# A change to a kernel

A Trainium2 kernel in Tile. Each change is traced through the code before it is run; then its result is given, and at the end why.

## The inputs

From the reference program:

~~~python
D_MODEL = 1024
BATCH = 1
SEQ = 1024
DEPTH = 1
GRID_W = 64
CTX_LEN = 256
FF_HALF = 2816
F_GROUPS = 4
F_GROUP_DIM = 128
F_WIDTH = F_GROUPS * F_GROUP_DIM
M_HEADS = 4
M_HEAD_DIM = 256
M_WIDTH = M_HEADS * M_HEAD_DIM
CONV_K = 3
CHUNK = 128
N_ADA = 9
EPS = 1e-6
COL_F = 0
COL_Q = COL_F + F_WIDTH
COL_K = COL_Q + M_WIDTH
COL_V = COL_K + M_WIDTH
COL_O = COL_V + M_WIDTH
COL_GATES = COL_O + M_WIDTH
COL_BR = COL_GATES + 4 * M_HEADS
IN_WIDTH = COL_BR + 2 * D_MODEL
kernel_name = "hybrid_fourier_mlstm_dit_layer"
_drawn_inputs = setup_inputs
def setup_inputs(seed: int = 0) -> dict:
    key = jax.random.key(seed)
    ks = jax.random.split(key, 20)
    nrm = lambda k, shape, s: jax.random.normal(k, shape, jnp.float32) * s
    D = D_MODEL
    b_in = nrm(ks[10], (DEPTH, IN_WIDTH), 0.02)
    f_bias = jnp.linspace(3.0, 6.0, M_HEADS, dtype=jnp.float32)
    b_in = b_in.at[:, COL_GATES + M_HEADS:COL_GATES + 2 * M_HEADS].add(f_bias)
    b_in = b_in.at[:, COL_GATES + 3 * M_HEADS:COL_GATES + 4 * M_HEADS].add(f_bias)
    return {
        "x": nrm(ks[0], (BATCH, SEQ, D), 1.0),
        "c": nrm(ks[1], (BATCH, D), 1.0),
        "ctx": nrm(ks[2], (BATCH, CTX_LEN, D), 1.0),
        "c_ctx": nrm(ks[3], (D,), 1.0),
        "w_ada": nrm(ks[4], (DEPTH, D, N_ADA * D), D ** -0.5),
        "b_ada": nrm(ks[5], (DEPTH, N_ADA * D), 0.02),
        "norm_g": 1.0 + nrm(ks[6], (DEPTH, 6, D), 0.05),
        "w13_a": nrm(ks[7], (DEPTH, D, 2 * FF_HALF), D ** -0.5),
        "w2_a": nrm(ks[8], (DEPTH, FF_HALF, D), FF_HALF ** -0.5),
        "w_in": nrm(ks[9], (DEPTH, D, IN_WIDTH), D ** -0.5),
        "b_in": b_in,
        "conv_w": nrm(ks[11], (DEPTH, CONV_K, 2 * M_WIDTH), CONV_K ** -0.5),
        "conv_b": nrm(ks[12], (DEPTH, 2 * M_WIDTH), 0.02),
        "head_g": 1.0 + nrm(ks[13], (DEPTH, M_WIDTH), 0.05),
        "w_four": nrm(ks[14], (DEPTH, F_WIDTH, D), F_WIDTH ** -0.5),
        "w_mproj": nrm(ks[15], (DEPTH, M_WIDTH, D), M_WIDTH ** -0.5),
        "w_out": nrm(ks[16], (DEPTH, D, D), D ** -0.5),
        "w13_b": nrm(ks[17], (DEPTH, D, 2 * FF_HALF), D ** -0.5),
        "w2_b": nrm(ks[18], (DEPTH, FF_HALF, D), FF_HALF ** -0.5),
    }
def setup_inputs(seed=0):
    import zlib
    import numpy as np
    out = dict(_drawn_inputs(seed))
    spreads = {}
    factors = {'ctx': 3.633, 'conv_b': 8.0, 'head_g': 3.81}
    for name, (base, spread) in spreads.items():
        noise = np.random.default_rng([zlib.crc32(name.encode()), seed]).standard_normal(out[name].shape)
        drawn = base * np.exp(spread * noise) if base else spread * noise
        out[name] = __import__('jax').numpy.asarray(drawn.astype(out[name].dtype))
    for name, factor in factors.items():
        out[name] = (out[name] * factor).astype(out[name].dtype)
    return out
~~~

## The kernel

This version passes the check below. Parts that the changes do not touch are left out, as marked.

~~~python
import math
from collections import deque
from contextlib import ExitStack
import numpy as np
import concourse.bass as bass
import concourse.tile as tile
from concourse import mybir
F32 = mybir.dt.float32
F32R = mybir.dt.float32r
AF = mybir.ActivationFunctionType
ALU = mybir.AluOpType
P = 128
D = 1024
ND = D // P
SEQ = 1024
CTX = 256
TB = 512
NB = SEQ // TB
FF = 2816
NF = FF // P
HEADS = 4
DH = 256
NCH = SEQ // P
NCC = CTX // P
EPS = 1e-6
C_Q, C_K, C_V, C_O, C_G, C_BR = 512, 1536, 2560, 3584, 4608, 4624
SLOT = 514
NEG = -1.0e30
class Kernel:
    def __init__(self, tc, es, a, out):
        self.tc, self.nc, self.a, self.out = tc, tc.nc, a, out
        pool = lambda name, **kw: es.enter_context(tc.tile_pool(name=name, bufs=1, **kw))
        self.sb = pool("sb")
        self.ps = pool("ps", space=bass.MemoryType.PSUM)
        self.dr = pool("dr", space=bass.MemoryType.DRAM)
        self.n = 0
        self.bg = deque()
        self.rate = 1.0
        self.credit = 0.0
    def tick(self):
        self.credit = min(self.credit + self.rate, 8.0)
        while self.bg and self.credit >= 1.0:
            try:
                next(self.bg[0])
                self.credit -= 1.0
            except StopIteration:
                self.bg.popleft()
    def drain(self):
        while self.bg:
            for _ in self.bg.popleft():
                pass
    def later(self, *gens, rate=1.0):
        self.bg.extend(gens)
        self.rate = rate
    def name(self, s):
        self.n += 1
        return f"{s}_{self.n}"
    def const(self, shape, name, dt=F32):
        return self.sb.tile(shape, dt, tag=name, name=name)
    SLOTS = {"u": 16, "g": 36, "st": 4, "m": 4, "o": 8, "t": 4, "rb": 2, "acc": 1, "ld": 2, "wa": 2}
    def slot(self, tag, dt=F32, shape=None):
        t = self.sb.tile([P, SLOT], dt, tag=tag, bufs=self.SLOTS[tag], name=self.name(tag))
        return t if shape is None else t[:, :shape]
    def s512(self, tag, dt=F32):
        return self.slot(tag, dt)[:, :TB]
    def mm(self):
        return self.ps.tile([P, TB], F32, tag="mm", bufs=4, name=self.name("mm"))
    def aux(self, tag="aux"):
        return self.ps.tile([P, TB], F32, tag=tag, bufs=2, name=self.name(tag))
    def gslot(self, f):
        return self.s512("g" if f < 18 else "st" if f < 20 else "m", F32R)
    def scratch(self, shape, name):
        return self.dr.tile(shape, F32, tag=name, name=name)
    def small(self, shape, name, bufs=2, dt=F32):
        return self.sb.tile(shape, dt, tag=name, bufs=bufs, name=self.name(name))
    def wunit(self, src):
# ... lines 77 to 81 left out
        raw = self.sb.tile([P, 1024], F32, tag="wr", bufs=3, name=self.name("wr"))
        hi = self.sb.tile([P, 1024], F32R, tag="wh", bufs=3, name=self.name("wh"))
        lo = self.sb.tile([P, 1024], F32R, tag="wl", bufs=3, name=self.name("wl"))
# ... lines 85 to 91 left out
        return hv, lv
    def split_act(self, hi, lo, src):
        self.nc.scalar.copy(hi, src)
        self.nc.vector.tensor_tensor(lo, src, hi.bitcast(F32), op=ALU.subtract)
    def mm3(self, out, st, mv, first, last):
        sh, sl = st
        mh, ml = mv
        mul = self.nc.tensor.matmul
        mul(out, sh, mh, start=first, stop=False)
        mul(out, sh, ml, start=False, stop=False)
        mul(out, sl, mh, start=False, stop=last)
    def setup(self):
        nc, a = self.nc, self.a
        self.ident = self.const([P, P], "ident")
        nc.scalar.dma_start(self.ident, a["ident"])
        self.ones = self.const([P, 1], "ones")
        nc.vector.memset(self.ones, 1.0)
        self.mhalf = self.const([P, 16], "mhalf")
        nc.gpsimd.memset(self.mhalf, -0.5)
        def rows(parts, n, name, eng):
            t = self.s512("ld")
            r0 = 0
            for src in parts:
                src = src.rearrange("(r c) -> r c", c=P)
                r = src.shape[0]
                eng.dma_start(t[r0 : r0 + r, :P], src)
                r0 += r
            pt = self.aux()
            nc.tensor.transpose(pt[:, :n], t[:n, :P], self.ident[:n, :n])
            col = self.const([P, n], name)
            nc.vector.tensor_copy(col, pt[:, :n])
            return col
        flat = lambda x: x.rearrange("a b -> (a b)")
        ca = rows([a["c"][0], a["c_ctx"], flat(a["norm_g"][0])], 64, "ca", nc.sync)
        self.norm_g = ca[:, 16:64]
        self.sc = self.const([P, ND, 2], "sc")
        nc.scalar.activation(self.sc[:, :, 0], ca[:, 0:8], AF.Silu)
        nc.scalar.activation(self.sc[:, :, 1], ca[:, 8:16], AF.Silu)
        self.rows = rows
        self.ada = [self.const([P, 72], "ada_l"), self.const([P, 40], "ada_c")]
        self.sgl = {}
        self.b_ada = rows([a["b_ada"][0]], 72, "cb", nc.gpsimd)
        self.sch = self.const([P, ND, 2], "sch", F32R)
        self.scl = self.const([P, ND, 2], "scl", F32R)
        self.split_act(self.sch, self.scl, self.sc)
    def setup_rest(self):
        nc, a = self.nc, self.a
        flat = lambda x: x.rearrange("a b -> (a b)")
        rows = self.rows
        b = a["b_in"][0]
        self.prm = rows(
            [flat(a["conv_w"][0]), a["conv_b"][0], a["head_g"][0], b[C_Q:C_V], b[C_O:C_G], b[C_BR:]],
            112, "cc", nc.gpsimd)
        self.hp = self.const([P, 112], "hp")
        nc.vector.tensor_scalar_mul(self.hp, self.prm, 0.5)
        self.cv = self.const([P, 4, 16], "cv")
        pv = self.prm[:, :64].rearrange("p (i t) -> p i t", t=16)
        nc.vector.tensor_scalar_mul(self.cv[:, :, 0:8], pv[:, :, 0:8], 0.5)
        nc.vector.tensor_scalar_mul(self.cv[:, :, 8:16], pv[:, :, 8:16], 1.0 / 32.0)
        self.gb = self.const([100, 1], "gb")
        nc.gpsimd.memset(self.gb, 0.0)
        for r, c in ((0, 4), (32, 12), (64, 0), (96, 8)):
            nc.gpsimd.dma_start(self.gb[r : r + 4, :], b[C_G + c : C_G + c + 4].unsqueeze(1))
        self.zero36 = self.const([36, P], "zero36")
        nc.gpsimd.memset(self.zero36, 0.0)
        self.mask = self.const([P, 2, P], "mask")
        nc.gpsimd.dma_start(self.mask, a["mask"])
    def ada_first(self):
        nc = self.nc
        w = self.a["w_ada"][0]
        for hf in range(2):
            for ch in (1, 0):
                c0 = ch * D + hf * TB
                pt = self.mm()
                for k in range(ND):
                    t, wh, wl = self.s512("g"), self.s512("m", F32R), self.s512("m", F32R)
                    nc.sync.dma_start(t, w[k * P : (k + 1) * P, c0 : c0 + TB])
                    self.split_act(wh, wl, t)
                    self.mm3(pt[:2, :], (self.sch[:, k, :], self.scl[:, k, :]), (wh, wl), k == 0, k == ND - 1)
                row = self.s512("t")
                nc.scalar.copy(row[:2, :], pt[:2, :])
                pc = self.aux()
                for d in range(4):
                    nc.tensor.transpose(pc[:, 2 * d : 2 * d + 2], row[:2, d * P : (d + 1) * P], self.ident[:2, :2])
                j = slice(ch * 8 + hf * 4, ch * 8 + hf * 4 + 4)
                pv = pc[:, :8].rearrange("p (d s) -> p d s", s=2)
                for s in (1, 0):
                    nc.vector.tensor_tensor(self.ada[s][:, j], pv[:, :, s], self.b_ada[:, j], op=ALU.add)
            yield hf
    def ada_rest(self, streams, chunks):
        nc = self.nc
        w = self.a["w_ada"][0]
        for ch in chunks:
            for hf in range(2):
                acc = {s: self.s512("o") for s in streams}
                for k in range(ND):
                    t = self.s512("wa")
                    nc.sync.dma_start(t, w[k * P : (k + 1) * P, ch * D + hf * TB : ch * D + (hf + 1) * TB])
                    yield
                    for s in streams:
                        if k == 0:
                            nc.vector.tensor_scalar_mul(acc[s], t, self.sc[:, k, s : s + 1])
                        else:
                            nc.vector.scalar_tensor_tensor(acc[s], t, self.sc[:, k, s : s + 1], acc[s],
                                                           op0=ALU.mult, op1=ALU.add)
                for s in streams:
                    pt = self.aux()
                    for d in range(4):
                        nc.tensor.matmul(pt[:, d : d + 1], acc[s][:, d * P : (d + 1) * P], self.ones,
                                         start=True, stop=True)
                    c = slice(ch * 8 + hf * 4, ch * 8 + hf * 4 + 4)
                    nc.vector.tensor_tensor(self.ada[s][:, c], pt[:, :4], self.b_ada[:, c], op=ALU.add)
    def pre(self, s, i, halves=(0, 1)):
        nc = self.nc
        key = ("pre", s, i)
        if key not in self.sgl:
            self.sgl[key] = self.const([P, ND], f"pre{s}{i}")
        t = self.sgl[key]
        ada, g = self.ada[s], self.norm_g
        o, n = 4 * halves[0], 4 * len(halves)
        nc.vector.scalar_tensor_tensor(
            t[:, o : o + n], ada[:, (3 * i + 1) * 8 + o : (3 * i + 1) * 8 + o + n], 1.0,
            g[:, 2 * i * 8 + o : 2 * i * 8 + o + n], op0=ALU.add, op1=ALU.mult)
        return t, ada[:, 3 * i * 8 : 3 * i * 8 + 8]
    def post(self, s, i):
        nc = self.nc
        t = self.const([P, ND], f"post{s}{i}")
        nc.vector.scalar_tensor_tensor(
            t, self.ada[s][:, (3 * i + 2) * 8 : (3 * i + 3) * 8], 1.0 if i == 1 else 0.5,
            self.norm_g[:, (2 * i + 1) * 8 : (2 * i + 2) * 8], op0=ALU.mult, op1=ALU.mult)
        return t
    def rstd_of(self, ssq, n, width, name=None):
        nc = self.nc
        t = self.small([P, 16], "rs_t", bufs=4)
        nc.vector.tensor_scalar(t[:, :n], ssq, 1.0 / width, EPS, op0=ALU.mult, op1=ALU.add)
        r = self.const([P, n], name) if name else self.small([P, 16], "rs_r", bufs=4)[:, :n]
        nc.gpsimd.tensor_tensor(r, t[:, :n], self.mhalf[:, :n], op=ALU.pow)
        return r
    def rows_bcast(self, rstd, n):
        pt = self.aux()
        for j in range(n):
            self.nc.tensor.matmul(pt[:, j * P : (j + 1) * P], rstd[:, j : j + 1].to_broadcast([P, P]), self.ident,
                                  start=True, stop=True)
        return pt[:, : n * P]
    def sumsq(self, tiles, T, out, name=None):
        nc = self.nc
        acc = self.slot("acc")[:, :T]
        for d in range(ND):
            if d == 0:
                nc.scalar.activation(acc, tiles[d], AF.Square)
            else:
                sq = self.slot("t")[:, :T]
                nc.scalar.activation(sq, tiles[d], AF.Square)
                nc.vector.tensor_tensor(acc, acc, sq, op=ALU.add)
            yield
        n = T // P
        pt = self.aux()
        for j in range(n):
            nc.tensor.matmul(pt[:, j : j + 1], acc[:, j * P : (j + 1) * P], self.ones, start=True, stop=True)
        out.append(self.rstd_of(pt[:, :n], n, D, name))
    def load_x(self, src, T, name, out, keep=None):
        nc = self.nc
        n = T // P
        xT = self.scratch([D, T], f"xT_{name}")
        ssq = self.small([P, 16], "x_ssq")
        tiles = []
        for j0 in range(0, n, 2):
            xs = {}
            for j in range(2):
                for hf in range(2):
                    x = xs[j, hf] = self.s512("st")
                    r = (j0 + j) * P
                    (nc.scalar if keep else nc.sync).dma_start(x, src[r : r + P, hf * TB : (hf + 1) * TB])
                    junk = self.s512("t")
                    q = 2 * (j0 + j) + hf
                    nc.scalar.activation(junk, x, AF.Square, accum_out=ssq[:, q : q + 1])
                yield
            for d0 in range(0, ND, 2):
                pt = self.aux("qc" if d0 % 4 else "aux")
                for i in range(2):
                    for j in range(2):
                        o = i * 256 + j * P
                        c = ((d0 + i) % 4) * P
                        nc.tensor.transpose(pt[:, o : o + P], xs[j, d0 // 4][:, c : c + P], self.ident)
                o = self.s512(keep or "m")
                nc.scalar.copy(o, pt)
                ov = o.rearrange("p (i t) -> p i t", i=2)
                nc.gpsimd.dma_start(
                    xT[d0 * P : (d0 + 2) * P, j0 * P : (j0 + 2) * P].rearrange("(i p) t -> p i t", p=P), ov)
                tiles += [ov[:, 0, :], ov[:, 1, :]]
                yield
        tot = self.small([P, 16], "x_tot")
        sv = ssq[:, : 2 * n].rearrange("p (j h) -> p j h", h=2)
        nc.vector.tensor_tensor(tot[:, :n], sv[:, :, 0], sv[:, :, 1], op=ALU.add)
        out += [xT, self.rstd_of(tot[:, :n], n, D, f"rx_{name}"), tiles]
    def prenorm(self, tiles, rstd, T, s, i, u, stages=None):
        nc = self.nc
        hi, lo = u
        pt = self.rows_bcast(rstd[0], T // P)
        rb = self.slot("rb")[:, :T]
        nc.scalar.copy(rb, pt)
        if stages is None:
            sc, sh = self.pre(s, i)
        for d in range(ND):
            if stages is not None and d % 4 == 0:
                hf = next(stages)
                sc, sh = self.pre(s, i, (hf,))
            x = tiles(d)
            yield
            t = self.slot("t")[:, :T]
            nc.vector.scalar_tensor_tensor(t, x, sc[:, d : d + 1], rb, op0=ALU.mult, op1=ALU.mult)
            nc.scalar.activation(hi[d], t, AF.Identity, bias=sh[:, d : d + 1])
            nc.vector.scalar_tensor_tensor(lo[d], t, sh[:, d : d + 1], hi[d].bitcast(F32),
                                           op0=ALU.add, op1=ALU.subtract)
    def reload(self, scr, T, c0=0):
        def f(d):
            t = self.slot("ld")[:, :T]
            self.nc.gpsimd.dma_start(t, scr[d * P : (d + 1) * P, c0 : c0 + T])
            return t
        return f
    def new_u(self, tag="u"):
        hs = [self.s512(tag, F32R) for _ in range(ND)]
        ls = [self.s512(tag, F32R) for _ in range(ND)]
        return hs, ls
    def ffn_in(self, w13, uh, ul):
        nc = self.nc
        w = w13.rearrange("(k p) c -> p k c", p=P)
        g = []
        for f in range(NF):
            ab = []
            for col in (f * P, FF + f * P):
                ww = self.wunit(w[:, :, col : col + P])
                pt = self.mm()
                for k in range(ND):
                    self.mm3(pt, (ww[0][:, k, :], ww[1][:, k, :]), (uh[k], ul[k]), k == 0, k == ND - 1)
                ab.append(pt)
            sil = self.s512("t")
            nc.scalar.activation(sil, ab[0], AF.Silu)
            nc.vector.tensor_tensor(sil, ab[1], sil, op=ALU.mult)
            gh, gl = self.gslot(f), self.gslot(f)
            self.split_act(gh, gl, sil)
            g.append((gh, gl))
        return g
    def proj_out(self, w2, g):
        w = w2.rearrange("(k p) c -> p k c", p=P)
        nk = w.shape[1]
        res = []
        for dp in range(ND // 2):
            pd = [self.mm(), self.mm()]
            for k0 in range(0, nk, 4):
                wh, wl = self.wunit(w[:, k0 : min(k0 + 4, nk), dp * 256 : (dp + 1) * 256])
                for kk in range(wh.shape[1]):
                    k = k0 + kk
                    for j in range(2):
                        c = slice(j * P, (j + 1) * P)
                        self.mm3(pd[j], (wh[:, kk, c], wl[:, kk, c]), g[k], k == 0, k == nk - 1)
            for j in range(2):
                o = self.s512("o")
                self.nc.scalar.copy(o, pd[j])
                res.append(o)
        return res
    def gain(self, s, i):
        if ("post", s, i) not in self.sgl:
            self.sgl["post", s, i] = self.post(s, i)
        return self.sgl["post", s, i]
    def residual(self, o, T, s, i, base, scr=None, c0=0, r=None, name=None):
        nc = self.nc
        q = []
        yield from self.sumsq(o, T, q)
        sg = self.gain(s, i)
        pt = self.rows_bcast(q[0], T // P)
        rb = self.slot("rb")[:, :T]
        nc.scalar.copy(rb, pt)
        for d in range(ND):
            b = base(d)
            yield
            nc.vector.tensor_tensor(o[d], o[d], rb, op=ALU.mult)
            nc.vector.scalar_tensor_tensor(o[d], o[d], sg[:, d : d + 1], b, op0=ALU.mult, op1=ALU.add)
            if scr is not None:
                nc.gpsimd.dma_start(scr[d * P : (d + 1) * P, c0 : c0 + T], o[d])
        if r is not None:
            yield from self.sumsq(o, T, r, name)
    def ffn_ctx_in(self, w13, uh, ul):
        nc = self.nc
        w = w13.rearrange("(k p) c -> p k c", p=P)
        g = []
        for c in range(6):
            wid = 512 if c < 5 else 256
            if c < 5:
                halves = [[self.mm(), self.mm()], [self.mm(), self.mm()]]
            else:
                halves = [[self.mm(), self.mm()]]
            for k0 in range(0, ND, 2):
                cols = [h * FF + c * 512 for h in range(2)]
                wk = w[:, k0 : k0 + 2, :]
                if c < 5:
                    units = [wk[:, :, o : o + 512] for o in cols]
                else:
                    units = [[wk[:, :, o : o + 256] for o in cols]]
                for h, src in enumerate(units):
                    ww = self.wunit(src)
                    for kk in range(2):
                        k = k0 + kk
                        for tt in range(2):
                            s = slice(tt * P, (tt + 1) * P)
                            self.mm3(halves[h][tt], (uh[k][:, s], ul[k][:, s]), (ww[0][:, kk, :], ww[1][:, kk, :]),
                                     k == 0, k == ND - 1)
            gt = []
            for tt in range(2):
                pa = halves[0][tt][:, :wid]
                pb = halves[1][tt][:, :wid] if c < 5 else halves[0][tt][:, 256:512]
                sil = self.s512("t")
                nc.scalar.activation(sil[:, :wid], pa, AF.Silu)
                nc.vector.tensor_tensor(sil[:, :wid], pb, sil[:, :wid], op=ALU.mult)
                gt.append(sil)
            for f2 in range(wid // 256):
                pt = self.aux()
                for i in range(2):
                    for tt in range(2):
                        o = i * 256 + tt * P
                        s = (2 * f2 + i) * P
                        nc.tensor.transpose(pt[:, o : o + P], gt[tt][:, s : s + P], self.ident)
                gh, gl = self.s512("g", F32R), self.s512("g", F32R)
                self.split_act(gh, gl, pt)
                for i in range(2):
                    g.append((gh[:, i * 256 : (i + 1) * 256], gl[:, i * 256 : (i + 1) * 256]))
        return g
    def ffn_ctx_out(self, w2, g):
        nc = self.nc
        w = w2.rearrange("(k p) c -> p k c", p=P)
        pd = [[self.mm(), self.mm()], [self.mm(), self.mm()]]
        for k in range(NF):
            wh, wl = self.wunit(w[:, k : k + 1, :])
            for tt in range(2):
                s = slice(tt * P, (tt + 1) * P)
                for h in range(2):
                    c = slice(h * TB, (h + 1) * TB)
                    self.mm3(pd[tt][h], (g[k][0][:, s], g[k][1][:, s]), (wh[:, 0, c], wl[:, 0, c]),
                             k == 0, k == NF - 1)
        ssq = self.small([P, 16], "x_ssq")
        os = []
        for tt in range(2):
            for h in range(2):
                o = self.s512("o")
                nc.vector.tensor_copy(o, pd[tt][h])
                junk = self.s512("t")
                nc.scalar.activation(junk, o, AF.Square, accum_out=ssq[:, 2 * tt + h : 2 * tt + h + 1])
                os.append(o)
        return os, ssq
    def ctx_residual(self, os, ssq, base, scr, r):
        nc = self.nc
        tot = self.small([P, 16], "x_tot")
        sv = ssq[:, :4].rearrange("p (j h) -> p j h", h=2)
        nc.vector.tensor_tensor(tot[:, :2], sv[:, :, 0], sv[:, :, 1], op=ALU.add)
        rstd = self.rstd_of(tot[:, :2], 2, D)
        for tt in range(2):
            for h in range(2):
                nc.vector.tensor_scalar_mul(os[2 * tt + h], os[2 * tt + h], rstd[:, tt : tt + 1])
            yield
        sg = self.gain(1, 0)
        res = []
        for d in range(ND):
            pt = self.aux()
            for tt in range(2):
                c = (d % 4) * P
                nc.tensor.transpose(pt[:, tt * P : (tt + 1) * P], os[2 * tt + d // 4][:, c : c + P], self.ident)
            b = base(d)
            yield
            o = self.slot("o")[:, :CTX]
            nc.vector.scalar_tensor_tensor(o, pt[:, :CTX], sg[:, d : d + 1], b, op0=ALU.mult, op1=ALU.add)
            nc.gpsimd.dma_start(scr[d * P : (d + 1) * P, :], o)
            res.append(o)
        yield from self.sumsq(res, CTX, r, "rc1")
    def conv(self, xs, T, ct, out):
        nc = self.nc
        w = lambda i: self.cv[:, i, ct : ct + 1]
        t = self.slot("t")[:, :T]
        nc.vector.tensor_scalar(t, xs[:, 1 : T + 1], w(1), w(3), op0=ALU.mult, op1=ALU.add)
        nc.vector.scalar_tensor_tensor(t, xs[:, 0:T], w(0), t, op0=ALU.mult, op1=ALU.add)
        nc.vector.scalar_tensor_tensor(t, xs[:, 2 : T + 2], w(2), t, op0=ALU.mult, op1=ALU.add)
        th = self.slot("t")[:, :T]
        nc.scalar.activation(th, t, AF.Tanh, scale=1.0 if ct < 8 else 16.0)
        nc.vector.scalar_tensor_tensor(out, th, 1.0, t, op0=ALU.add, op1=ALU.mult)
    def tok_major(self, wcol, stat, ntt, sinks):
        w = self.a["w_in"][0].rearrange("(k p) c -> p k c", p=P)
        ps = [self.mm() for _ in range(ntt)]
        for k0 in range(0, ND, 2):
            ww = self.wunit(w[:, k0 : k0 + 2, wcol : wcol + 512])
            for kk in range(2):
                k = k0 + kk
                for tt in range(ntt):
                    self.mm3(ps[tt], stat(k, tt), (ww[0][:, kk, :], ww[1][:, kk, :]), k == 0, k == ND - 1)
        for tt in range(ntt):
            sinks(tt, ps[tt])
    def bias_row(self, col):
        t = self.s512("rb")
        self.nc.gpsimd.dma_start(t, self.a["b_in"][0][col : col + 512].unsqueeze(0).to_broadcast([P, 512]))
        return t
    def v_sink(self, v, nchunk, base, brow):
        nc = self.nc
        def sink(tt, pt):
            c = base + tt
            for i in range(2):
                t = v[i][c // 2][:, (c % 2) * 257 : (c % 2) * 257 + 257]
                nc.vector.tensor_tensor(t[:, :256], pt[:, i * 256 : (i + 1) * 256], brow[:, i * 256 : (i + 1) * 256],
                                        op=ALU.add)
                nc.gpsimd.memset(t[:, 256:257], 1.0)
        return sink
    def gate_weights(self):
        nc = self.nc
        raw = self.sb.tile([P, 1024], F32, tag="wr", bufs=3, name=self.name("wr"))
        hi = self.sb.tile([P, 1024], F32R, tag="wh", bufs=3, name=self.name("wh"))
        lo = self.sb.tile([P, 1024], F32R, tag="wl", bufs=3, name=self.name("wl"))
        src = self.small([P, ND, 16], "wg", bufs=1)
        w = self.a["w_in"][0].rearrange("(k p) c -> p k c", p=P)
        nc.gpsimd.dma_start(src, w[:, :, C_G : C_G + 16])
        rv, hv, lv = (t[:, :800].rearrange("p (k c) -> p k c", k=ND) for t in (raw, hi, lo))
        nc.gpsimd.memset(raw[:, :800], 0.0)
        for r, c in ((0, 4), (32, 12), (64, 0), (96, 8)):
            nc.vector.tensor_copy(rv[:, :, r : r + 4], src[:, :, c : c + 4])
        nc.scalar.copy(hv, rv)
        nc.vector.tensor_tensor(lv, rv, hv.bitcast(F32), op=ALU.subtract)
        return hv, lv
    def gate_rows(self, psums, T, m0, full, nm):
        nc = self.nc
        R = 36
        n = T // P
        NC = n * len(psums)
        sm = lambda k: self.const([R, k], self.name("gr"))
        dirs = ((slice(0, 4), 1), (slice(32, 36), -1))
        bl, cml, mm, mi, ml, dec = (self.small([R, 9], f"gr{i}", bufs=1) for i in range(6))
        for t in (bl, cml, mm, mi, ml):
            nc.gpsimd.memset(t, 0.0)
# ... lines 525 to 527 left out
        for hb, ps in enumerate(psums):
# ... lines 529 to 570 left out
        nc.vector.tensor_tensor(ml[:, :NC], mi[:, :NC], cml[:, :NC], op=ALU.max)
        mo = self.const([R, 1], f"mo_{nm}")
        nc.gpsimd.memset(mo, 0.0)
        nc.vector.tensor_copy(mo[f], mm[f, NC : NC + 1])
# ... lines 575 to 579 left out
        nc.gpsimd.dma_start(ds[4:8, :], dec[32:36, :NC])
        db = self.const([P, 8, NC], f"db_{nm}")
        nc.gpsimd.dma_start(db, ds.unsqueeze(0).to_broadcast([P, 8, NC]))
        nq = 4 if full else 1
        cols = self.const([P, nq, NC, 8], f"cols_{nm}")
        for hb, (b, r, cm, e) in enumerate(halves):
            v3 = lambda t: t.rearrange("p (c t) -> p c t", t=P)
            bc = lambda t: t[:, hb * n : (hb + 1) * n].unsqueeze(2).to_broadcast([R, n, P])
            qs = []
            wk = self.slot("u")[:R, :T]
            nc.vector.tensor_tensor(v3(wk), v3(r), bc(ml), op=ALU.subtract)
            nc.scalar.activation(wk, wk, AF.Exp)
            qs.append(wk)
            if full:
                M = cm
                nc.vector.tensor_tensor(v3(M), v3(cm), bc(mi), op=ALU.max)
# ... lines 596 to 600 left out
                qs += [e, b, M]
            for q, t in enumerate(qs):
                pt = self.aux()
                for j in range(n):
# ... lines 605 to 608 left out
        return cols, rs, db, mo
    def state_step(self, ktok, vaug, wk, dec, C, new):
        nc = self.nc
        kw = self.small([P, DH], "kw")
        nc.scalar.activation(kw, ktok, AF.Copy, scale=wk)
        for i in range(2):
            pt = self.aux()
            nc.tensor.matmul(pt[:, :257], kw[:, i * P : (i + 1) * P], vaug, start=True, stop=True)
            s = slice(i * 257, (i + 1) * 257)
            if C is None:
                nc.vector.tensor_copy(new[:, s], pt[:, :257])
            else:
                nc.vector.scalar_tensor_tensor(new[:, s], C[:, s], dec, pt[:, :257], op0=ALU.mult, op1=ALU.add)
    def ctx_project(self, u):
        nc = self.nc
        uh, ul = u
        stat = lambda k, tt: (uh[k][:, tt * P : (tt + 1) * P], ul[k][:, tt * P : (tt + 1) * P])
        gw = self.gate_weights()
        pg = self.mm()
        for k in range(ND):
            self.mm3(pg[:100, :CTX], (gw[0][:, k, :], gw[1][:, k, :]), (uh[k], ul[k]), k == 0, k == ND - 1)
        gates = self.gate_rows([pg], CTX, None, False, "c")
        kt = [self.slot("u") for _ in range(HEADS)]
        va = [self.slot("o") for _ in range(HEADS)]
        for c in range(2):
            raw = [None, None]
            def sink(tt, pt):
                raw[tt] = self.s512("u")
                nc.scalar.copy(raw[tt], pt)
            self.tok_major(C_K + c * 512, stat, 2, sink)
            for f in range(4):
                ct = 4 * c + f
                pt = self.aux()
                for tt in range(2):
                    nc.tensor.transpose(pt[:, tt * P : (tt + 1) * P], raw[tt][:, f * P : (f + 1) * P], self.ident)
                xs = self.slot("wa")
                nc.gpsimd.memset(xs[:, 0:1], 0.0)
                nc.gpsimd.memset(xs[:, CTX + 1 : CTX + 2], 0.0)
                nc.scalar.activation(xs[:, 1 : CTX + 1], pt[:, :CTX], AF.Identity, bias=self.prm[:, 80 + ct : 81 + ct])
                kf = self.slot("ld")[:, :CTX]
                self.conv(xs, CTX, 8 + ct, kf)
                pt = self.aux()
                for tt in range(2):
                    nc.tensor.transpose(pt[:, tt * P : (tt + 1) * P], kf[:, tt * P : (tt + 1) * P], self.ident)
                h, i = ct // 2, ct % 2
                dst = kt[h][:, :512].rearrange("p (c d) -> p c d", c=2)[:, :, i * P : (i + 1) * P]
                nc.vector.tensor_copy(dst, pt[:, :256].rearrange("p (c d) -> p c d", c=2))
        for c in range(2):
            br = self.bias_row(C_V + c * 512)
            self.tok_major(C_V + c * 512, stat, 2, self.v_sink([[va[2 * c]], [va[2 * c + 1]]], 2, 0, br))
        cols, rs, db, mo = gates
        self.cst = self.scratch([HEADS * 2, P, SLOT], "cst")
        for h in range(HEADS):
            for d in range(2):
                C = None
                i = d * 4 + h
                for c in ((0, 1), (1, 0))[d]:
                    N = C if C is not None else self.slot("st")
                    self.state_step(kt[h][:, c * 256 : (c + 1) * 256], va[h][:, c * 257 : (c + 1) * 257],
                                    cols[:, 0, c, i : i + 1], db[:, i, c : c + 1], C, N)
                    C = N
                nc.gpsimd.dma_start(self.cst[h * 2 + d], C)
        self.m0 = mo
    def feat_major(self, col, u2, sink):
        w = self.a["w_in"][0].rearrange("(k p) c -> p k c", p=P)
        ww = self.wunit(w[:, :, col : col + P])
        ps = [self.mm() for _ in range(NB)]
        for b in range(NB):
            for k in range(ND):
                self.mm3(ps[b], (ww[0][:, k, :], ww[1][:, k, :]), (u2[b][0][k], u2[b][1][k]), k == 0, k == ND - 1)
        sink(ps)
    def gate_proj(self, col, pc, scr, r, u2):
        nc = self.nc
        def sink(ps):
            for b in range(NB):
                t = self.s512("t")
                nc.scalar.activation(t, ps[b], AF.Tanh, bias=self.hp[:, pc : pc + 1], scale=0.5)
                nc.gpsimd.dma_start(scr[r * P : (r + 1) * P, b * TB : (b + 1) * TB], t)
        self.feat_major(col, u2, sink)
    def qk_proj(self, ct, u2):
        nc = self.nc
        outs = [self.s512("u") for _ in range(NB)]
        def sink(ps):
            xs = [self.slot("wa") for _ in range(NB)]
            bias = self.prm[:, 72 + ct : 73 + ct]
            ev = lambda o, i: nc.scalar.activation(o, i, AF.Identity, bias=bias)
            nc.gpsimd.memset(xs[0][:, 0:1], 0.0)
            nc.gpsimd.memset(xs[1][:, TB + 1 : TB + 2], 0.0)
            ev(xs[0][:, 1 : TB + 1], ps[0])
            ev(xs[1][:, 1 : TB + 1], ps[1])
            nc.vector.tensor_copy(xs[1][:, 0:1], xs[0][:, TB : TB + 1])
            nc.vector.tensor_copy(xs[0][:, TB + 1 : TB + 2], xs[1][:, 1:2])
            for b in range(NB):
                self.conv(xs[b], TB, ct, outs[b])
        self.feat_major(C_Q + ct * P, u2, sink)
        return outs
    def mlstm_head(self, h, q, k, v, gates):
        nc = self.nc
        cols, rs, db, _ = gates
        at = lambda t, i, c: t[i][c // 4][:, (c % 4) * P : (c % 4 + 1) * P]
# ... lines 709 to 720 left out
        st = []
# ... lines 722 to 730 left out
        for c in range(NCH):
            rv = rs.rearrange("(d h) t -> d h t", d=2)[:, h, c * P : (c + 1) * P]
            A, B = self.s512("m"), self.s512("m")
            W = A[:, :256].rearrange("p (d s) -> p d s", d=2)
            nc.sync.dma_start(W, rv.unsqueeze(0).to_broadcast([P, 2, P]))
            SW = A[:, 256:512].rearrange("p (d s) -> p d s", d=2)
# ... lines 737 to 740 left out
            S = self.aux()
# ... lines 742 to 786 left out
            nc.gpsimd.dma_start(dst, hT)
    def fourier_cols(self, u2):
        nc = self.nc
        kc = self.s512("rb")
        nc.sync.dma_start(kc[:, :256], self.a["dft64"])
        self.z1 = [self.scratch([SEQ, 512], f"z1_{i}") for i in range(2)]
        br = self.bias_row(0)
        for b in range(NB):
            def sink(tt, pt):
                z = self.s512("t")
                nc.vector.tensor_tensor(z, pt, br, op=ALU.add)
                for i in range(2):
                    po = self.aux()
                    nc.tensor.matmul(po, kc[:, i * P : (i + 1) * P], z, start=True, stop=True)
                    o = self.s512("t")
                    nc.scalar.copy(o, po)
                    r0 = b * TB + tt * P
                    nc.gpsimd.dma_start(self.z1[i][r0 : r0 + P, :], o)
            self.tok_major(0, lambda k, tt: (u2[b][0][k][:, tt * P : (tt + 1) * P], u2[b][1][k][:, tt * P : (tt + 1) * P]),
                           4, sink)
    def fourier_rest(self):
# ... lines 808 to 812 left out
        for j in range(8):
# ... lines 814 to 818 left out
            Y = [self.s512("acc"), self.s512("t")]
# ... lines 820 to 885 left out
    def store_out(self, hs, b):
        nc = self.nc
        for j in range(TB // P):
            for hf in range(2):
                pt = self.aux()
                for i in range(4):
                    nc.tensor.transpose(pt[:, i * P : (i + 1) * P], hs[hf * 4 + i][:, j * P : (j + 1) * P], self.ident)
                o = self.s512("t")
                (nc.scalar.copy if hf else nc.vector.tensor_copy)(o, pt)
                r = b * TB + j * P
                nc.gpsimd.dma_start(self.out[0, r : r + P, hf * TB : (hf + 1) * TB], o)
                yield
    def run(self):
        nc, a = self.nc, self.a
        w13, w2 = a["w13_a"][0], a["w2_a"][0]
        x = a["x"][0]
        block = lambda t, b: t[b * TB : (b + 1) * TB, :]
        xc = []
        lx = self.load_x(a["ctx"][0], CTX, "c", xc, keep="o")
        self.setup()
        for _ in lx:
            pass
        us = [self.slot("u", F32R) for _ in range(ND)]
        uc = [u[:, :CTX] for u in us], [u[:, CTX : 2 * CTX] for u in us]
        for _ in self.prenorm(lambda d: xc[2][d], xc[1:], CTX, 1, 0, uc, self.ada_first()):
            pass
        self.setup_rest()
        xl = [[], []]
        self.later(*[self.load_x(block(x, b), TB, str(b), xl[b]) for b in range(NB)], self.ada_rest([0, 1], [2]),
                   rate=1.0)
        self.credit = -6.0
        g = self.ffn_ctx_in(w13, *uc)
        nxt = self.new_u()
        self.later(self.prenorm(self.reload(xl[0][0], TB), xl[0][1:], TB, 0, 0, nxt), rate=1.0)
        os, ssq = self.ffn_ctx_out(w2, g)
        self.drain()
        self.h1c = self.scratch([D, CTX], "h1c")
        self.h1 = self.scratch([D, SEQ], "h1")
        rc1, r1 = [], [[], []]
        self.later(self.ctx_residual(os, ssq, self.reload(xc[0], CTX), self.h1c, rc1), self.ada_rest([0, 1], [3, 4]),
                   rate=1.5)
        for b in range(NB):
            u = nxt
            g = self.ffn_in(w13, *u)
            self.drain()
            if b == 0:
                nxt = self.new_u()
                self.later(self.prenorm(self.reload(xl[1][0], TB), xl[1][1:], TB, 0, 0, nxt), rate=0.5)
            else:
                us = [self.slot("u", F32R) for _ in range(ND)]
                uc = [t[:, :CTX] for t in us], [t[:, CTX : 2 * CTX] for t in us]
                self.later(self.prenorm(self.reload(self.h1c, CTX), rc1, CTX, 1, 1, uc), rate=0.5)
            o = self.proj_out(w2, g)
            self.drain()
            res = self.residual(o, TB, 0, 0, self.reload(xl[b][0], TB), self.h1, b * TB, r1[b], f"r1_{b}")
            if b == 0:
                self.later(res, self.ada_rest([0], [5, 6, 7, 8]), rate=2.0)
            else:
                self.later(res, rate=2.0)
        u2 = [self.new_u("g") for _ in range(NB)]
        for b in range(NB):
            self.later(self.prenorm(self.reload(self.h1, TB, b * TB), r1[b], TB, 0, 1, u2[b]), rate=2.0)
        self.ctx_project(uc)
        self.drain()
        gw = self.gate_weights()
        pg = [self.mm() for _ in range(NB)]
        for b in range(NB):
            for k in range(ND):
                self.mm3(pg[b][:100, :], (gw[0][:, k, :], gw[1][:, k, :]), (u2[b][0][k], u2[b][1][k]),
                         k == 0, k == ND - 1)
        gates = self.gate_rows(pg, TB, self.m0, True, "l")
        self.fourier_cols(u2)
        self.hn = self.scratch([D, SEQ], "hn")
        self.th_o, self.th_f, self.th_m = (self.scratch([D, SEQ], f"th_{i}") for i in "ofm")
        fill = [(col, pc, scr, r) for col, pc, scr in ((C_O, 88, self.th_o), (C_BR, 96, self.th_f),
                                                       (C_BR + D, 104, self.th_m)) for r in range(ND)]
        v = None
        for h in range(HEADS):
            if h % 2 == 0:
                v = [[self.slot("u") for _ in range(4)] for _ in range(2)]
                br = self.bias_row(C_V + h * DH)
                for b in range(NB):
                    self.tok_major(C_V + h * DH,
                                   lambda k, tt: (u2[b][0][k][:, tt * P : (tt + 1) * P],
                                                  u2[b][1][k][:, tt * P : (tt + 1) * P]),
                                   4, self.v_sink(v, NCH, b * 4, br))
            q = [self.qk_proj(2 * h + i, u2) for i in range(2)]
            k = [self.qk_proj(8 + 2 * h + i, u2) for i in range(2)]
            self.mlstm_head(h, q, k, v[h % 2], gates)
            if h == 0:
# ... lines 976 to 980 left out
        nxt = None
# ... lines 982 to 989 left out
        w13, w2 = a["w13_b"][0], a["w2_b"][0]
# ... lines 991 to 1004 left out
_INS = ["x", "c", "ctx", "c_ctx", "w_ada", "b_ada", "norm_g", "w13_a", "w2_a", "w_in", "b_in", "conv_w", "conv_b",
        "head_g", "w_four", "w_mproj", "w_out", "w13_b", "w2_b"]
def constants():
    def cs(n):
        i = np.arange(n)
        ph = 2.0 * np.pi * ((i[:, None] * i[None, :]) % n) / n
        return np.cos(ph), np.sin(ph)
# ... lines 1012 to 1024 left out
def emit(tc, a, out):
    with ExitStack() as es:
        k = Kernel(tc, es, a, out)
        k.run()
        return k
def kernel(**inputs):
# ... lines 1031 to 1036 left out
    for n, x in host.items():
        arrays[f"in_{n}_dram"] = x
        a[n] = nc.dram_tensor(f"in_{n}_dram", x.shape, mybir.dt.from_np(x.dtype), kind="ExternalInput").ap()
    out = nc.dram_tensor("out_0_dram", (1, SEQ, D), F32, kind="ExternalOutput").ap()
# ... lines 1041 to 1045 left out
~~~

## The check

Each version is built for the chip and then run in the instruction-level simulator with its race detector on. The run must end, and the outputs must be finite and agree with the reference within bounds. A version can fail by a data race, a semaphore race, a deadlock, NaN or inf, wrong values, a read of memory that it has not written, or a refusal by the build. The simulator fills memory that was never written with NaN and refuses most reads of bytes that still belong to an earlier tile. Tile gives a tile its slot at its first write; tiles of one tag take their slots in the order in which the code first writes them, while other ready work may be reordered; a deadlock over slots is found when the kernel is built.

## Change 1, to the kernel above

~~~diff
--- before.py
+++ after.py
@@ -57,7 +57,7 @@
         return f"{s}_{self.n}"
     def const(self, shape, name, dt=F32):
         return self.sb.tile(shape, dt, tag=name, name=name)
-    SLOTS = {"u": 16, "g": 36, "st": 4, "m": 4, "o": 8, "t": 4, "rb": 2, "acc": 1, "ld": 2, "wa": 2}
+    SLOTS = {"u": 16, "g": 36, "st": 4, "m": 4, "o": 8, "t": 3, "b": 2, "rb": 2, "acc": 1, "ld": 2, "wa": 2}
     def slot(self, tag, dt=F32, shape=None):
         t = self.sb.tile([P, SLOT], dt, tag=tag, bufs=self.SLOTS[tag], name=self.name(tag))
         return t if shape is None else t[:, :shape]
@@ -142,8 +142,9 @@
         self.prm = rows(
             [flat(a["conv_w"][0]), a["conv_b"][0], a["head_g"][0], b[C_Q:C_V], b[C_O:C_G], b[C_BR:]],
             112, "cc", nc.gpsimd)
-        self.hp = self.const([P, 112], "hp")
-        nc.vector.tensor_scalar_mul(self.hp, self.prm, 0.5)
+        self.hp = self.prm
+        for c in (slice(64, 72), slice(88, 112)):
+            nc.vector.tensor_scalar_mul(self.prm[:, c], self.prm[:, c], 0.5)
         self.cv = self.const([P, 4, 16], "cv")
         pv = self.prm[:, :64].rearrange("p (i t) -> p i t", t=16)
         nc.vector.tensor_scalar_mul(self.cv[:, :, 0:8], pv[:, :, 0:8], 0.5)
@@ -240,7 +241,7 @@
             if d == 0:
                 nc.scalar.activation(acc, tiles[d], AF.Square)
             else:
-                sq = self.slot("t")[:, :T]
+                sq = self.slot("b")[:, :T]
                 nc.scalar.activation(sq, tiles[d], AF.Square)
                 nc.vector.tensor_tensor(acc, acc, sq, op=ALU.add)
             yield
@@ -249,20 +250,20 @@
         for j in range(n):
             nc.tensor.matmul(pt[:, j : j + 1], acc[:, j * P : (j + 1) * P], self.ones, start=True, stop=True)
         out.append(self.rstd_of(pt[:, :n], n, D, name))
-    def load_x(self, src, T, name, out, keep=None):
+    def load_x(self, src, T, name, out, keep=False):
         nc = self.nc
         n = T // P
         xT = self.scratch([D, T], f"xT_{name}")
         ssq = self.small([P, 16], "x_ssq")
-        tiles = []
+        tiles = [self.slot("o")[:, :T] for _ in range(ND)] if keep else []
         for j0 in range(0, n, 2):
             xs = {}
             for j in range(2):
                 for hf in range(2):
-                    x = xs[j, hf] = self.s512("st")
+                    x = xs[j, hf] = self.s512("st" if keep else "o")
                     r = (j0 + j) * P
                     (nc.scalar if keep else nc.sync).dma_start(x, src[r : r + P, hf * TB : (hf + 1) * TB])
-                    junk = self.s512("t")
+                    junk = self.s512("b")
                     q = 2 * (j0 + j) + hf
                     nc.scalar.activation(junk, x, AF.Square, accum_out=ssq[:, q : q + 1])
                 yield
@@ -273,17 +274,23 @@
                         o = i * 256 + j * P
                         c = ((d0 + i) % 4) * P
                         nc.tensor.transpose(pt[:, o : o + P], xs[j, d0 // 4][:, c : c + P], self.ident)
-                o = self.s512(keep or "m")
-                nc.scalar.copy(o, pt)
-                ov = o.rearrange("p (i t) -> p i t", i=2)
-                nc.gpsimd.dma_start(
-                    xT[d0 * P : (d0 + 2) * P, j0 * P : (j0 + 2) * P].rearrange("(i p) t -> p i t", p=P), ov)
-                tiles += [ov[:, 0, :], ov[:, 1, :]]
+                pv = pt.rearrange("p (i t) -> p i t", i=2)
+                tok = slice(j0 * P, (j0 + 2) * P)
+                if keep:
+                    for i in range(2):
+                        nc.scalar.copy(tiles[d0 + i][:, tok], pv[:, i, :])
+                else:
+                    o = self.s512("o")
+                    nc.scalar.copy(o, pt)
+                    nc.gpsimd.dma_start(xT[d0 * P : (d0 + 2) * P, tok].rearrange("(i p) t -> p i t", p=P),
+                                        o.rearrange("p (i t) -> p i t", i=2))
                 yield
         tot = self.small([P, 16], "x_tot")
         sv = ssq[:, : 2 * n].rearrange("p (j h) -> p j h", h=2)
         nc.vector.tensor_tensor(tot[:, :n], sv[:, :, 0], sv[:, :, 1], op=ALU.add)
         out += [xT, self.rstd_of(tot[:, :n], n, D, f"rx_{name}"), tiles]
+        for d, t in enumerate(tiles):
+            nc.gpsimd.dma_start(xT[d * P : (d + 1) * P, :], t)
     def prenorm(self, tiles, rstd, T, s, i, u, stages=None):
         nc = self.nc
         hi, lo = u
@@ -298,7 +305,7 @@
                 sc, sh = self.pre(s, i, (hf,))
             x = tiles(d)
             yield
-            t = self.slot("t")[:, :T]
+            t = self.slot("b")[:, :T]
             nc.vector.scalar_tensor_tensor(t, x, sc[:, d : d + 1], rb, op0=ALU.mult, op1=ALU.mult)
             nc.scalar.activation(hi[d], t, AF.Identity, bias=sh[:, d : d + 1])
             nc.vector.scalar_tensor_tensor(lo[d], t, sh[:, d : d + 1], hi[d].bitcast(F32),
@@ -411,7 +418,9 @@
                         o = i * 256 + tt * P
                         s = (2 * f2 + i) * P
                         nc.tensor.transpose(pt[:, o : o + P], gt[tt][:, s : s + P], self.ident)
-                gh, gl = self.s512("g", F32R), self.s512("g", F32R)
+                tag = "uuuuggssmmw"[len(g) // 2]
+                tag = {"u": "u", "g": "g", "s": "st", "m": "m", "w": "wa"}[tag]
+                gh, gl = self.s512(tag, F32R), self.s512(tag, F32R)
                 self.split_act(gh, gl, pt)
                 for i in range(2):
                     g.append((gh[:, i * 256 : (i + 1) * 256], gl[:, i * 256 : (i + 1) * 256]))
@@ -434,7 +443,7 @@
             for h in range(2):
                 o = self.s512("o")
                 nc.vector.tensor_copy(o, pd[tt][h])
-                junk = self.s512("t")
+                junk = self.s512("b")
                 nc.scalar.activation(junk, o, AF.Square, accum_out=ssq[:, 2 * tt + h : 2 * tt + h + 1])
                 os.append(o)
         return os, ssq
@@ -502,7 +511,7 @@
         raw = self.sb.tile([P, 1024], F32, tag="wr", bufs=3, name=self.name("wr"))
         hi = self.sb.tile([P, 1024], F32R, tag="wh", bufs=3, name=self.name("wh"))
         lo = self.sb.tile([P, 1024], F32R, tag="wl", bufs=3, name=self.name("wl"))
-        src = self.small([P, ND, 16], "wg", bufs=1)
+        src = self.s512("b")[:, :P].rearrange("p (k c) -> p k c", k=ND)
         w = self.a["w_in"][0].rearrange("(k p) c -> p k c", p=P)
         nc.gpsimd.dma_start(src, w[:, :, C_G : C_G + 16])
         rv, hv, lv = (t[:, :800].rearrange("p (k c) -> p k c", k=ND) for t in (raw, hi, lo))
@@ -586,7 +595,7 @@
             v3 = lambda t: t.rearrange("p (c t) -> p c t", t=P)
             bc = lambda t: t[:, hb * n : (hb + 1) * n].unsqueeze(2).to_broadcast([R, n, P])
             qs = []
-            wk = self.slot("u")[:R, :T]
+            wk = r
             nc.vector.tensor_tensor(v3(wk), v3(r), bc(ml), op=ALU.subtract)
             nc.scalar.activation(wk, wk, AF.Exp)
             qs.append(wk)
@@ -900,61 +909,57 @@
         w13, w2 = a["w13_a"][0], a["w2_a"][0]
         x = a["x"][0]
         block = lambda t, b: t[b * TB : (b + 1) * TB, :]
-        xc = []
-        lx = self.load_x(a["ctx"][0], CTX, "c", xc, keep="o")
+        ctx_u = lambda us: ([t[:, :CTX] for t in us], [t[:, CTX : 2 * CTX] for t in us])
+        xl, xc = [[], []], []
         self.setup()
-        for _ in lx:
+        for _ in self.load_x(block(x, 0), TB, "0", xl[0], keep=True):
             pass
-        us = [self.slot("u", F32R) for _ in range(ND)]
-        uc = [u[:, :CTX] for u in us], [u[:, CTX : 2 * CTX] for u in us]
-        for _ in self.prenorm(lambda d: xc[2][d], xc[1:], CTX, 1, 0, uc, self.ada_first()):
+        u = self.new_u()
+        for _ in self.prenorm(lambda d: xl[0][2][d], xl[0][1:], TB, 0, 0, u, self.ada_first()):
             pass
         self.setup_rest()
-        xl = [[], []]
-        self.later(*[self.load_x(block(x, b), TB, str(b), xl[b]) for b in range(NB)], self.ada_rest([0, 1], [2]),
-                   rate=1.0)
-        self.credit = -6.0
-        g = self.ffn_ctx_in(w13, *uc)
-        nxt = self.new_u()
-        self.later(self.prenorm(self.reload(xl[0][0], TB), xl[0][1:], TB, 0, 0, nxt), rate=1.0)
-        os, ssq = self.ffn_ctx_out(w2, g)
-        self.drain()
+        self.later(self.load_x(block(x, 1), TB, "1", xl[1]), self.ada_rest([0, 1], [2]),
+                   self.load_x(a["ctx"][0], CTX, "c", xc), rate=1.5)
+        self.credit = -10.0
         self.h1c = self.scratch([D, CTX], "h1c")
         self.h1 = self.scratch([D, SEQ], "h1")
         rc1, r1 = [], [[], []]
-        self.later(self.ctx_residual(os, ssq, self.reload(xc[0], CTX), self.h1c, rc1), self.ada_rest([0, 1], [3, 4]),
-                   rate=1.5)
         for b in range(NB):
-            u = nxt
             g = self.ffn_in(w13, *u)
             self.drain()
             if b == 0:
-                nxt = self.new_u()
-                self.later(self.prenorm(self.reload(xl[1][0], TB), xl[1][1:], TB, 0, 0, nxt), rate=0.5)
+                u = self.new_u()
+                self.later(self.prenorm(self.reload(xl[1][0], TB), xl[1][1:], TB, 0, 0, u), rate=0.5)
             else:
-                us = [self.slot("u", F32R) for _ in range(ND)]
-                uc = [t[:, :CTX] for t in us], [t[:, CTX : 2 * CTX] for t in us]
-                self.later(self.prenorm(self.reload(self.h1c, CTX), rc1, CTX, 1, 1, uc), rate=0.5)
+                uc = ctx_u([self.slot("u", F32R) for _ in range(ND)])
+                self.later(self.prenorm(self.reload(xc[0], CTX), xc[1:], CTX, 1, 0, uc), rate=0.5)
             o = self.proj_out(w2, g)
             self.drain()
-            res = self.residual(o, TB, 0, 0, self.reload(xl[b][0], TB), self.h1, b * TB, r1[b], f"r1_{b}")
+            self.later(self.residual(o, TB, 0, 0, self.reload(xl[b][0], TB), self.h1, b * TB, r1[b], f"r1_{b}"),
+                       rate=2.0)
             if b == 0:
-                self.later(res, self.ada_rest([0], [5, 6, 7, 8]), rate=2.0)
-            else:
-                self.later(res, rate=2.0)
-        u2 = [self.new_u("g") for _ in range(NB)]
-        for b in range(NB):
-            self.later(self.prenorm(self.reload(self.h1, TB, b * TB), r1[b], TB, 0, 1, u2[b]), rate=2.0)
-        self.ctx_project(uc)
+                self.later(self.ada_rest([0, 1], [3, 4]), self.ada_rest([0], [5, 6, 7, 8]), rate=3.0)
+        u2 = []
+        def enter(b):
+            u2.append(self.new_u("g"))
+            yield from self.prenorm(self.reload(self.h1, TB, b * TB), r1[b], TB, 0, 1, u2[b])
+        self.later(enter(0), enter(1), rate=1.0)
+        g = self.ffn_ctx_in(w13, *uc)
+        os, ssq = self.ffn_ctx_out(w2, g)
         self.drain()
+        self.later(self.ctx_residual(os, ssq, self.reload(xc[0], CTX), self.h1c, rc1), rate=2.0)
         gw = self.gate_weights()
         pg = [self.mm() for _ in range(NB)]
         for b in range(NB):
             for k in range(ND):
                 self.mm3(pg[b][:100, :], (gw[0][:, k, :], gw[1][:, k, :]), (u2[b][0][k], u2[b][1][k]),
                          k == 0, k == ND - 1)
+        uc = ctx_u([self.slot("u", F32R) for _ in range(ND)])
+        self.later(self.prenorm(self.reload(self.h1c, CTX), rc1, CTX, 1, 1, uc), rate=2.0)
+        self.fourier_cols(u2)
+        self.drain()
+        self.ctx_project(uc)
         gates = self.gate_rows(pg, TB, self.m0, True, "l")
-        self.fourier_cols(u2)
         self.hn = self.scratch([D, SEQ], "hn")
         self.th_o, self.th_f, self.th_m = (self.scratch([D, SEQ], f"th_{i}") for i in "ofm")
         fill = [(col, pc, scr, r) for col, pc, scr in ((C_O, 88, self.th_o), (C_BR, 96, self.th_f),
~~~

### Trace

1. The diff, in order.
 - SLOTS: "t" 4 to 3, new "b" 2.
 - setup_rest: `hp` becomes `prm`, columns 64:72 and 88:112 halved in place.
 - sumsq, prenorm, ffn_ctx_out: scratch moves from "t" to "b".
 - load_x: kept mode takes eight "o" tiles [128, T], writes them by token slice and stores them at the end; unkept mode takes inputs and outputs from "o".
 - ffn_ctx_in: eleven pairs over u, g, st, m, wa.
 - gate_weights: `src` from "b".
 - gate_rows: `wk = r`.
 - run: latent block 0 first, context FFN after both latent blocks, `pg` computed before `fourier_cols` and `ctx_project`, `gate_rows(pg, ...)` after both.

2. Space. One more slot of 514*4 = 2056 bytes, less `hp` (448) and "wg" (512): growth of about 1.1 KiB before padding. The total cannot be formed with gate_rows and mlstm_head partly left out.

3. Does `hp = prm` spoil a raw column? The row counts are 48 for conv_w, 16 for conv_b (48..63), 8 for head_g (64..71), 16 for the q and k biases (72..87), 8 for o (88..95), 16 for br (96..111): 112. Printed raw reads are `pv` on 0..63, `72 + ct` and `80 + ct` up to 87. Halved reads are 88, 96 and 104 in gate_proj. No printed raw read meets a halved column. head_g's reader is left out. `tensor_scalar_mul` on one SBUF operand in place, same addresses, is an element-by-element update, and Tile orders the later readers.

4. Kept load_x, T = 512. For j0 = 0, four "st" inputs; d0 = 0, 2, 4, 6 copy `pv[:, i, :]` (256 wide) into `tiles[d0 + i][:, 0:256]`; j0 = 2 fills 256:512. All 512 columns of eight "o" tiles are written before prenorm reads them. d0 = 4 reads `xs[j, 1]`, as needed. "st" has 4 slots and the second trip waits for the transposes of the first. The `xT` stores follow in code and are tracked. Closed.

5. Unkept load_x: four "o" inputs plus four "o" outputs make 8. With n = 4 the second trip takes slots whose transposes or stores are done. ada_rest starts after this generator ends and takes two accumulators. No cycle.

6. prenorm with `stages`: `next(stages)` yields 0 then 1, from ada_first's "m", "g" and "t" tiles. Columns 0..15 of both ada tiles exist before `pre`. Block 0 uses s = 0, i = 0. The later context prenorm calls `pre(1, 0)` with no stages, and those columns were written too. `u` takes all 16 slots; the next `new_u` waits for ffn_in's matmuls, which lie earlier in code.

7. ffn_ctx_in tags: chunks c = 0..4 make two pairs each and c = 5 makes one, 11 in all. `len(g) // 2` runs 0..10 over "uuuuggssmmw": u 8, g 4, st 4, m 4, wa 2 tiles. With uc in 8 of 16 "u" slots, 8 remain. "g" has 36; the two `enter` calls take 32, leaving 4. "st" and "m" were last used by ffn_in's gslot for f = 18..21, released by proj_out. ada_rest on "wa" was drained before proj_out of b = 1. The counts fit exactly.

8. "b" tag: two slots, each user reads its tile before a third is needed. `src` in gate_weights is read by four copies and then free. ctx_residual holds four `os` and makes eight `res` in 8 "o" slots: slots run out at d = 6, but `res[0]` is released once its store and its Square in sumsq have run, and those can run ahead. `os[0]` and `os[2]` free after d = 3. No cycle there.

9. PSUM tag "mm": 4 slots. `pg = [self.mm() for _ in range(NB)]` takes 2, and the matmuls into `pg[b][:100, :]` write them. Who reads `pg`, and when is it released? Its only printed reader is `gates = self.gate_rows(pg, TB, self.m0, True, "l")`, now after `fourier_cols(u2)` and `ctx_project(uc)`. Two slots thus remain.

10. fourier_cols, b = 0, calls tok_major with ntt = 4: `ps = [self.mm() for _ in range(ntt)]`. Trip k0 = 0, kk = 0: tt = 0 and tt = 1 take the two free slots; tt = 2 first writes a tile whose slot must come from `pg`, or from ps[0] or ps[1]. ps[0], and ps[1] likewise, is released by `sinks(tt, ps[tt])`, whose reads need the accumulation closed at k = 7, and k0 = 2 comes only after ps[2] and ps[3] at k0 = 0 in the PE code. Even if ps[0]'s matmuls were taken ahead of ps[2]'s, those independent chains need wunit tiles ("wr", "wh", "wl", 3 each; a call reads four units). The unit for k0 = 6 is a fourth tile, so it needs the first unit's slot, which is held until ps[2] and ps[3] have read it. ps[0] therefore cannot finish, and `pg` must be released.

11. Can gate_rows' reads of `pg` run early, since ready work may be reordered? The lines that evacuate `psums` are left out. What is printed: `self.m0` is set only at the end of ctx_project; gate_rows is also called inside ctx_project with `[pg]`, and the "gr0" to "gr5" tiles have bufs = 1 and are first written by that call before the "l" call. The context call needs its own `self.mm()`, first written after fourier_cols' eight mm tiles. Any working tile that the two calls share by tag keeps the same order: the "l" evacuation follows the context evacuation, which follows ps[2], which waits for `pg`. Only evacuation in gate_rows into uniquely tagged tiles would escape; the tile `wk` formerly took and the printed "gr0" to "gr5" tiles use shared tags.

12. In the old order gate_rows consumed `pg` directly after its matmuls, before fourier_cols. That protection is gone and nothing else printed releases the two slots.

13. `wk = r`: subtract and Exp in place on `r`; printed later uses are of e, b, M. Whether a hidden line reads `r` afterwards is not shown.

14. Weighing: layout, tag counts and column halving hold on printed lines. The one fault is the held `pg`: 2 + 4 live mm tiles against 4 slots, with the release behind the requesters. It is not a matter of timing, save for the hidden evacuation lines. A deadlock over slots found at build is the forecast.

Verdict before the run: it deadlocks (chance of passing: 5 in 100).

### Result

The version deadlocked.

~~~text
DeadlockException: Deadlock detected!
Tile gr0_1844_8915 (needed by I-8921, InstMemset from kernel.py::533) is waiting for a slot of tag 'gr0' of pool 'sb' (bufs=1); all of that tag's slots are held by gr0_1658_8222.
Tile gr1_1845_8916 (needed by I-8922, InstMemset from kernel.py::533) is waiting for a slot of tag 'gr1' of pool 'sb' (bufs=1); all of that tag's slots are held by gr1_1659_8223.
Tile gr2_1846_8917 (needed by I-8923, InstMemset from kernel.py::533) is waiting for a slot of tag 'gr2' of pool 'sb' (bufs=1); all of that tag's slots are held by gr2_1660_8224.
Tile gr3_1847_8918 (needed by I-8924, InstMemset from kernel.py::533) is waiting for a slot of tag 'gr3' of pool 'sb' (bufs=1); all of that tag's slots are held by gr3_1661_8225.
Tile gr4_1848_8919 (needed by I-8925, InstMemset from kernel.py::533) is waiting for a slot of tag 'gr4' of pool 'sb' (bufs=1); all of that tag's slots are held by gr4_1662_8226.
Tile wa_1707_8413 (needed by I-8414, InstMemset from kernel.py::654) is waiting for a slot of tag 'wa' of pool 'sb' (bufs=2); all of that tag's slots are held by wa_1695_8375, wa_1701_8394.
Tile wh_1571_7862 (needed by I-7865, InstTensorCopy from kernel.py::90) is waiting for a slot of tag 'wh' of pool 'sb' (bufs=3); all of that tag's slots are held by wh_1551_7742, wh_1560_7788, wh_1566_7826.
Tile mm_1528_7682 (needed by I-7753, InstMatmult from kernel.py::100) is waiting for a slot of tag 'mm' of pool 'ps' (bufs=4); all of that tag's slots are held by mm_1514_7616, mm_1515_7617, mm_1526_7680, mm_1527_7681.
Tile wr_1614_8037 (needed by I-8040, InstDMACopy from kernel.py::88) is waiting for a slot of tag 'wr' of pool 'sb' (bufs=3); all of that tag's slots are held by wr_1570_7861, wr_1599_7949, wr_1604_7985.
Tile ld_1618_8071 (needed by I-8072, InstDMACopy from kernel.py::316) is waiting for a slot of tag 'ld' of pool 'sb' (bufs=2); all of that tag's slots are held by ld_1611_8029, ld_1613_8035.
[cut]
~~~

## Trying a fix

Steps 9 to 12 found it: `mm_1514_7616` and `mm_1515_7617` are `pg`, `mm_1526_7680` and `mm_1527_7681` the first two `ps`, and `mm_1528_7682` the third. The printed list is cut. Taking `pg` after `ctx_project`, directly before `gate_rows`, removes the long hold.

~~~diff
--- before.py
+++ after.py
@@ -949,4 +949,9 @@
         self.drain()
         self.later(self.ctx_residual(os, ssq, self.reload(xc[0], CTX), self.h1c, rc1), rate=2.0)
+        uc = ctx_u([self.slot("u", F32R) for _ in range(ND)])
+        self.later(self.prenorm(self.reload(self.h1c, CTX), rc1, CTX, 1, 1, uc), rate=2.0)
+        self.fourier_cols(u2)
+        self.drain()
+        self.ctx_project(uc)
         gw = self.gate_weights()
         pg = [self.mm() for _ in range(NB)]
@@ -955,9 +960,4 @@
                 self.mm3(pg[b][:100, :], (gw[0][:, k, :], gw[1][:, k, :]), (u2[b][0][k], u2[b][1][k]),
                          k == 0, k == ND - 1)
-        uc = ctx_u([self.slot("u", F32R) for _ in range(ND)])
-        self.later(self.prenorm(self.reload(self.h1c, CTX), rc1, CTX, 1, 1, uc), rate=2.0)
-        self.fourier_cols(u2)
-        self.drain()
-        self.ctx_project(uc)
         gates = self.gate_rows(pg, TB, self.m0, True, "l")
         self.hn = self.scratch([D, SEQ], "hn")
~~~

`fourier_cols` then has four `mm` slots for four accumulators, and `self.m0` exists before `pg` is taken. `u2` stays in `g`. The context prenorm's `rb` must wait for `kc` or `br`, both held through `fourier_cols`; nothing there waits for that `rb`, so no cycle follows. Tile sizes are unchanged. The open risk is an unprinted reader of `r` or of raw `head_g`, so passing is likely but not certain. Chance of passing: 79 in 100.

The patched version passed the check.

The pass confirms that moving the gate projection behind `ctx_project` cures the fault, and no second slot deadlock shows; the patched version was not run on a chip. It gives up the change's early placing of `pg`. By the printed counts, placing `pg` between `fourier_cols` and `ctx_project` would also fit the four "mm" slots; that was not tried.

## Why change 1 failed

The deciding rule is the check's own: a tile gets its slot at its first write, in code order per tag, and when all slots of the tag are held, the next tile waits for the last use of a holder. Before the change, `gate_rows` read `pg` right after its matmuls, with `ctx_project` already issued, so nothing kept `fourier_cols` from getting all four "mm" slots.

On a chip. The build stops while the instructions are being ordered, so no program exists and nothing reaches a chip.

On a chip. The build stops while the instructions are being ordered, so no program exists and nothing reaches a chip.

The trace in hindsight. One sentence of step 6 says too much: at the first `pre` call `ada_first` has written only columns 0..3 and 8..11, which is all that this half uses, and 4..7 and 12..15 come before the second call; this has no part in the failure. Steps 9 and 10 decided the case and hold. Step 11 rested partly on left-out `gate_rows` lines; the waiting gr0 to gr4 tiles bear out the shared-tag argument it made from the printed `bufs=1`. The patched version still has `wk = r`, the halved `prm` columns and the new tags, so the doubts left in steps 2, 3 and 13 were no failures under this check.

To carry over. When a reader of tiles is moved behind other stages, count the tiles still held in that tag plus the tiles of it that each stage needs at once, against the tag's bufs, and check whether anything that the late reader needs, such as its inputs or its own bufs=1 tiles, keeps it from running early.
